# A change to a kernel

A Trainium2 kernel in Tile. Each change is traced through the code before it is run; then its result is given, and at the end why.

## The inputs

From the reference program:

~~~python
D_MODEL = 1024
BATCH = 1
SEQ = 256
DEPTH = 2
HEAD_DIM = 64
HEADS_PER_GROUP = D_MODEL // (2 * HEAD_DIM)
ATTN_GROUPS = ((128, 1), (512, 4), (2048, 16))
N_GROUPS = len(ATTN_GROUPS)
N_ATTN_HEADS = N_GROUPS * HEADS_PER_GROUP
GROUP_WIDTH = HEADS_PER_GROUP * HEAD_DIM
ATTN_OUT = GROUP_WIDTH
BLOCK = 128
REL_BUCKETS = 32
REL_MAX_DIST = 2048
NEG = -1e30
SSM_WIDTH = D_MODEL // 2
SSM_GROUP = 16
SSM_GROUPS = SSM_WIDTH // SSM_GROUP
SSM_STATE = 64
DT_MIN = 1e-3
DT_MAX = 1e-1
D_FF = 2816
QKV_COLS = 3 * N_GROUPS * GROUP_WIDTH
IN_COLS = QKV_COLS + SSM_WIDTH + 2 * D_MODEL
N_MOD = 9
EPS = 1e-6
kernel_name = "hybrid_dilated_attn_s5_macaron_adaln"
_drawn_inputs = setup_inputs
def setup_inputs(seed: int = 0) -> dict:
    key = jax.random.key(seed)
    ks = jax.random.split(key, 26)
    f32 = jnp.float32
    def nrm(k, shape, scale):
        return jax.random.normal(k, shape, f32) * scale
    G, P = SSM_GROUPS, SSM_STATE
    return {
        'x': nrm(ks[0], (BATCH, SEQ, D_MODEL), 1.0),
        'c': nrm(ks[1], (BATCH, D_MODEL), 1.0),
        'w_ada': nrm(ks[2], (DEPTH, D_MODEL, N_MOD * D_MODEL), 0.5 * D_MODEL ** -0.5),
        'b_ada': nrm(ks[3], (DEPTH, N_MOD * D_MODEL), 0.02),
        'norm_ffn1': 1.0 + nrm(ks[4], (DEPTH, D_MODEL), 0.05),
        'w_ffn1_in': nrm(ks[5], (DEPTH, D_MODEL, 2 * D_FF), D_MODEL ** -0.5),
        'w_ffn1_out': nrm(ks[6], (DEPTH, D_FF, D_MODEL), D_FF ** -0.5),
        'norm_mix': 1.0 + nrm(ks[7], (DEPTH, D_MODEL), 0.05),
        'w_in': nrm(ks[8], (DEPTH, D_MODEL, IN_COLS), D_MODEL ** -0.5),
        'rel_bias': nrm(ks[9], (REL_BUCKETS, N_ATTN_HEADS), 0.5),
        'lam_re': -0.5 + nrm(ks[10], (DEPTH, G, P), 0.01),
        'lam_im': jnp.tile(math.pi * jnp.arange(P, dtype=f32), (DEPTH, G, 1)),
        'log_dt': jax.random.uniform(ks[11], (DEPTH, G), f32, math.log(DT_MIN), math.log(DT_MAX)),
        'b_re': nrm(ks[12], (DEPTH, G, P, SSM_GROUP), (2 * SSM_GROUP) ** -0.5),
        'b_im': nrm(ks[13], (DEPTH, G, P, SSM_GROUP), (2 * SSM_GROUP) ** -0.5),
        'c_re': nrm(ks[14], (DEPTH, G, SSM_GROUP, P), SSM_STATE ** -0.5),
        'c_im': nrm(ks[15], (DEPTH, G, SSM_GROUP, P), SSM_STATE ** -0.5),
        'd_skip': nrm(ks[16], (DEPTH, G, SSM_GROUP), 1.0),
        'w_glu': nrm(ks[17], (DEPTH, SSM_WIDTH, 2 * D_MODEL), SSM_WIDTH ** -0.5),
        'w_attn_proj': nrm(ks[18], (DEPTH, ATTN_OUT, D_MODEL), ATTN_OUT ** -0.5),
        'w_out': nrm(ks[19], (DEPTH, D_MODEL, D_MODEL), D_MODEL ** -0.5),
        'norm_ffn2': 1.0 + nrm(ks[20], (DEPTH, D_MODEL), 0.05),
        'w_ffn2_in': nrm(ks[21], (DEPTH, D_MODEL, 2 * D_FF), D_MODEL ** -0.5),
        'w_ffn2_out': nrm(ks[22], (DEPTH, D_FF, D_MODEL), D_FF ** -0.5),
        'final_norm': 1.0 + nrm(ks[23], (D_MODEL,), 0.05),
    }
def setup_inputs(seed=0):
    import zlib
    import numpy as np
    out = dict(_drawn_inputs(seed))
    spreads = {}
    factors = {'b_ada': 2.945,
     'norm_ffn1': 5.343,
     'norm_mix': 7.953,
     'rel_bias': 2.725,
     'lam_re': 64.0,
     'lam_im': 56.288,
     'log_dt': 64.0,
     'b_re': 64.0,
     'b_im': 64.0,
     'c_re': 64.0,
     'c_im': 64.0,
     'norm_ffn2': 5.115}
    for name, (base, spread) in spreads.items():
        noise = np.random.default_rng([zlib.crc32(name.encode()), seed]).standard_normal(out[name].shape)
        drawn = base * np.exp(spread * noise) if base else spread * noise
        out[name] = __import__('jax').numpy.asarray(drawn.astype(out[name].dtype))
    for name, factor in factors.items():
        out[name] = (out[name] * factor).astype(out[name].dtype)
    return out
~~~

## The kernel

This version passes the check below. Parts that the changes do not touch are left out, as marked.

~~~python
import math
from contextlib import ExitStack
import numpy as np
import concourse.bass as bass
import concourse.tile as tile
from concourse import mybir
from concourse._compat import with_exitstack
F32 = mybir.dt.float32
F32R = mybir.dt.float32r
I32 = mybir.dt.int32
AF = mybir.ActivationFunctionType
ALU = mybir.AluOpType
PSUM = bass.MemoryType.PSUM
DRAM = bass.MemoryType.DRAM
D = 1024
S = 256
L = 2
DFF = 2816
# ... lines 19 to 21 left out
KC = D // 128
FC = DFF // 128
SW = 512
EPS = 1e-6
NEG = -1e30
GROUPS = ((128, 1), (512, 4), (2048, 16))
# ... lines 28 to 73 stand in the diff
    base = ctx.enter_context(tc.tile_pool(name="base", bufs=1))
    ring = ctx.enter_context(tc.tile_pool(name="ring", bufs=1))
    pp = ctx.enter_context(tc.tile_pool(name="pp", bufs=8, space=PSUM))
    dr = ctx.enter_context(tc.tile_pool(name="dr", bufs=1, space=DRAM))
    tmp = ctx.enter_context(tc.tile_pool(name="tmp", bufs=2))
    def bank(name):
        return pp.tile([128, 512], F32, tag="ps", name=name)
    pos = {u: i for i, u in enumerate(order)}
    state = {"dma": 0, "done": set(), "low": 0, "split": 0, "half": 0, "tile": 0, "ada": 0}
    raw = {}
    halves = {}
    def pump():
        while state["dma"] < len(order) and state["dma"] < state["low"] + RAW:
            kind, i = order[state["dma"]]
            t = ring.tile([128, 2048], F32, tag="raw", bufs=RAW, name="raw")
            SY.dma_start(out=t, in_=(wpk if kind == "w" else wada)[i])
            raw[(kind, i)] = t
            state["dma"] += 1
    def finish(u):
        state["done"].add(pos[u])
# ... lines 94 to 99 stand in the diff
            return
        u = ("w", i // 2)
        assert u in raw, (u, state["dma"], state["low"], order[state["low"]])
        src = raw[u][:, (i % 2) * 1024:(i % 2) * 1024 + 1024]
        hi = ring.tile([128, 8, 128], F32R, tag="hi", bufs=NHB, name="whi")
        lo = ring.tile([128, 8, 128], F32R, tag="lo", bufs=NHB, name="wlo")
        A.copy(out=hi.rearrange("p a b -> p (a b)"), in_=src)
        V.tensor_sub(out=lo.rearrange("p a b -> p (a b)"), in0=src, in1=hi.rearrange("p a b -> p (a b)"))
        halves[i] = (hi, lo)
        state["split"] += 1
# ... lines 110 to 115 stand in the diff
            split_one()
    def half():
        i = state["half"]
        look()
        assert i in halves, (i, state["split"], state["dma"], state["low"], order[state["low"]])
        state["half"] += 1
        return halves.pop(i)
    cur = [None, 0]
    def wtile():
        if cur[0] is None or cur[1] == 8:
            cur[0], cur[1] = half(), 0
        k = cur[1]
        cur[1] += 1
        return cur[0][0][:, k, :], cur[0][1][:, k, :]
    def mm3(ps, wh, wl, hh, hl, start, stop):
# ... lines 131 to 179 stand in the diff
        return s
    MU, AD, SU = ALU.mult, ALU.add, ALU.subtract
    def ts(o, i, s1, op0, s2=None, op1=None):
        if op1 is None:
            V.tensor_scalar(out=o, in0=i, scalar1=s1, scalar2=None, op0=op0)
        else:
            V.tensor_scalar(out=o, in0=i, scalar1=s1, scalar2=s2, op0=op0, op1=op1)
    def tt(o, a, b, op):
        V.tensor_tensor(out=o, in0=a, in1=b, op=op)
    def stt(o, a, s, b, op0, op1):
# ... lines 190 to 196 stand in the diff
            stat["acc"] = t
    def stat_add(k):
        if k > 0:
            V.tensor_tensor(out=stat["acc"], in0=stat["acc"], in1=stat.pop(k), op=ALU.add)
    def stat_mm():
        acc = stat["acc"]
        stat["ps"] = bank("stat")
        for t in range(2):
            T.matmul(stat["ps"][:, t:t + 1], lhsT=acc[:, 128 * t:128 * t + 128], rhs=ones[:, 0:1], start=True, stop=True)
    def rstd_start():
        ms, mh = (tmp.tile([128, 2], F32, name=n, tag=n, bufs=1) for n in ("ms", "mh"))
        i0 = tmp.tile([128, 2], I32, name="ri", tag="ri", bufs=1)
        ts(ms, stat["ps"][:, 0:2], 1.0 / D, MU, EPS, AD)
        ts(i0, ms.bitcast(I32), -0.5, MU, 1597463007.0, AD)
        ts(mh, ms, -0.5, MU)
        ys = [i0.bitcast(F32)[:, c:c + 1] for c in range(2)]
        for n in range(3):
            tn = [tmp.tile([128, 1], F32, name="rt", tag="rt", bufs=4) for c in range(2)]
            yn = [tmp.tile([128, 1], F32, name="rn", tag="rn", bufs=4) for c in range(2)]
            for c in range(2):
                stt(tn[c], ys[c], mh[:, c:c + 1], ys[c], MU, MU)
            for c in range(2):
                stt(yn[c], tn[c], 1.5, ys[c], AD, MU)
            ys = yn
        return ys
    def rstd_spread(ys):
        ps = bank("rstd")
        for t in range(2):
            T.matmul(ps[:, 128 * t:128 * t + 128], lhsT=ys[t].to_broadcast([128, 128]), rhs=ident,
                     start=True, stop=True)
        return ps[:, :S]
    def split_act(src, hi, lo):
        A.copy(out=hi, in_=src)
        V.tensor_sub(out=lo, in0=src, in1=hi)
# ... lines 231 to 237 stand in the diff
        for k in range(KC):
            a = base.tile([128, S], F32R, name=f"hh{k}", tag=f"hh{k}")
            b = base.tile([128, S], F32R, name=f"hl{k}", tag=f"hl{k}")
            t = ts_[k]
            A.activation(out=a, in_=t, func=AF.Identity, bias=shift[:, k:k + 1])
            if k + 1 < KC:
                first(k + 1)
            stt(b, t, shift[:, k:k + 1], a, AD, SU)
            hh.append(a)
            hl.append(b)
        return hh, hl
    def add_to_x(k, ps, gate):
        V.scalar_tensor_tensor(out=xs[k], in0=ps, scalar=gate[:, k:k + 1], in1=xs[k], op0=ALU.mult, op1=ALU.add)
    NLT = L * 16
    def small(name, n=NLT, dt=F32):
        return base.tile([128, n], dt, name=name)
# ... lines 254 to 259 stand in the diff
        r = pool.tile([128, n], F32, name="e1", tag="e1")
# ... lines 261 to 299 stand in the diff
            return math.ldexp(math.floor(m * 2 ** bits) / 2 ** bits, e)
# ... lines 301 to 359 stand in the diff
        eb = pool.tile([33, NG, TLEN], F32, name="eb")
        tb = pool.tile([33, 24], F32, name="tb")
        G.dma_start(out=eb, in_=emat)
        G.dma_start(out=tb, in_=tbl)
        for g in range(NG):
            ps = bank("vps")
            T.matmul(ps[:8, :TLEN], lhsT=tb[:, 8 * g:8 * g + 8], rhs=eb[:, g, :], start=True, stop=True)
# ... lines 367 to 383 left out
    rests = []
    def do_rests():
        while rests:
            rests.pop(0)()
    def run_side(gens, n=1):
        for _ in range(n):
            while gens:
                try:
                    next(gens[0])
# ... lines 393 to 541 stand in the diff
            cT = [sp.tile([128, 16, 32], F32, name="cT", tag=("qc", "qs")[i], bufs=2) for i in range(2)]
            cw = sp.tile([128, 3, 16, 32], F32, name="cw")
            G.dma_start(out=bT, in_=bmat[l])
            for i in range(2):
                G.dma_start(out=cT[i], in_=cmat[l, :, i])
            frb = fre[:, 16 * l:16 * l + 16].unsqueeze(2).to_broadcast([128, 16, 32])
            fib = fim[:, 16 * l:16 * l + 16].unsqueeze(2).to_broadcast([128, 16, 32])
            ct = sp.tile([128, 16, 32], F32, name="ct", tag="p1", bufs=1)
            G.tensor_tensor(out=cw[:, 0], in0=cT[0], in1=frb, op=MU)
            G.tensor_tensor(out=ct, in0=cT[1], in1=fib, op=MU)
            G.tensor_tensor(out=cw[:, 0], in0=cw[:, 0], in1=ct, op=SU)
            G.tensor_tensor(out=cw[:, 2], in0=cT[0], in1=fib, op=MU)
            G.tensor_tensor(out=ct, in0=cT[1], in1=frb, op=MU)
            G.tensor_tensor(out=cw[:, 2], in0=cw[:, 2], in1=ct, op=AD)
# ... lines 556 to 569 stand in the diff
                c = 16 * l + s
                f1, f2 = fhi[:, c:c + 1], flo[:, c:c + 1]
                b = sp.tile([128, S], F32, name="tb0", tag="tb0", bufs=2)
                n = sp.tile([128, S], F32, name="tb1", tag="tb1", bufs=2)
                ts(b, tvec, fsum[:, c:c + 1], MU, MAGIC, AD)
                ts(b, b, MAGIC, SU)
# ... lines 576 to 579 left out
            def tab_trig(s):
# ... lines 581 to 583 left out
                A.activation(out=tab[:, 1], in_=n, func=AF.Sin, scale=2.0 * math.pi)
                A.activation(out=ab, in_=n, func=AF.Abs)
                A.activation(out=tab[:, 0], in_=ab, func=AF.Sin, scale=-2.0 * math.pi, bias=halfpi)
                tabs[s] = tab
            ev = {}
            now = [0]
# ... lines 590 to 596 stand in the diff
            tabs, prods, yps, phases, bus, yys = {}, {}, {}, {}, {}, {}
            def ssm_in(s):
                q, jj = divmod(s, 4)
                ps = bank("bu")
                for i in range(2):
                    T.matmul(ps[:, i * S:i * S + S], lhsT=bT[32 * jj:32 * jj + 32, i, q, :],
                             rhs=uT[32 * jj:32 * jj + 32, q, :], start=True, stop=True, tile_position=(32 * jj, 0))
                bus[s] = ps
            def ssm_turn(s):
                tab = tabs[s]
                pv = bus.pop(s).rearrange("p (i t) -> p i t", i=2)
                cb = tab[:, 0].unsqueeze(1).to_broadcast([128, 2, S])
# ... lines 609 to 616 left out
            def ssm_scan(s):
                c = 16 * l + s
                tab = tabs.pop(s)
                cb = tab[:, 0].unsqueeze(1).to_broadcast([128, 2, S])
# ... lines 621 to 688 left out
            def att_t(p, qt):
                pts[p, qt] = []
                for lg, st in pr.pop((p, qt)):
                    pt = bank("pt")
# ... lines 693 to 702 left out
            def att_v(p, qt):
# ... lines 704 to 706 left out
                pb = pts.pop((p, qt))
# ... lines 708 to 738 left out
            def v_quad(b):
                t = mp.tile([128, 3, 2, 256], F32, name="vt", tag="vt", bufs=2)
                for g in range(3):
                    ps = bank("v")
                    hs = [half(), half()]
                    for tt_ in range(2):
                        o = ps[:, 256 * tt_:256 * tt_ + 256]
                        for k in range(KC):
                            a, b2 = hs[k // 4]
                            wh = a[:, 2 * (k % 4):2 * (k % 4) + 2, :].rearrange("p a b -> p (a b)")
                            wl = b2[:, 2 * (k % 4):2 * (k % 4) + 2, :].rearrange("p a b -> p (a b)")
                            sl = slice(128 * tt_, 128 * tt_ + 128)
# ... lines 751 to 756 left out
            def qk_pair(p):
                t = mp.tile([128, 6, S], F32, name="qk", tag="qk", bufs=2)
                for i in range(6):
                    ps = bank("qk")
                    wh, wl = half()
# ... lines 762 to 775 left out
            th = {}
            tslots = []
            for i in range(3):
# ... lines 779 to 785 stand in the diff
                        wh, wl = half()
                        for k in range(KC):
                            mm3(ps[:, j * S:j * S + S], wh[:, k, :], wl[:, k, :], hh[k], hl[k], k == 0, k == KC - 1)
                        tock()
# ... lines 790 to 796 stand in the diff
                for j in range(2):
                    for k in range(4):
# ... lines 799 to 805 stand in the diff
                for q in (pb, pa):
                    wh, wl = half()
                    for j in range(2):
                        for k in range(4):
                            mm3(q[:, j * S:j * S + S], wh[:, 4 * j + k, :], wl[:, 4 * j + k, :], yh[:, k], yl[:, k], k == 0, k == 3)
# ... lines 811 to 816 left out
                for j in range(2):
                    k = 2 * dp + j
                    a = base.tile([128, S], F32R, name=f"hh{k}", tag=f"hh{k}")
                    b = base.tile([128, S], F32R, name=f"hl{k}", tag=f"hl{k}")
                    split_act(th[0, dp][:, j * S:j * S + S], a, b)
                    mh.append(a)
# ... lines 823 to 828 stand in the diff
                for j in range(4):
                    mm3(pss[j][:, :S], hs[j][0][:, k, :], hs[j][1][:, k, :], mh[k], ml[k], k == 0, k == KC - 1)
            for d in range(KC):
                if d < 4:
                    ps = pss[d]
                else:
                    ps = bank("mo")
# ... lines 836 to 861 stand in the diff
def pack_layer(l, a):
    seq = []
    def cols(t, n):
        seq.append(t[:, n])
    def ffn(w_in, w_out):
# ... lines 867 to 893 left out
        for gi in range(2):
# ... lines 895 to 908 left out
    return np.concatenate(seq, axis=0)
def t5_bucket(dist):
    max_exact = 16
    d = np.maximum(dist, max_exact).astype(np.float32)
    large = max_exact + (np.log(d / max_exact) / np.log(2048 / max_exact) * (32 - max_exact)).astype(np.int32)
    large = np.minimum(large, 31)
    return np.where(dist < max_exact, dist, large).astype(np.int32)
def layouts(a):
# ... lines 917 to 941 stand in the diff
            delta = n - 255
            if delta >= 0 and delta % d == 0 and delta <= w:
                emat[int(t5_bucket(np.array(delta))), g, n] = 1.0
            else:
                emat[32, g, n] = NEG
# ... lines 947 to 964 stand in the diff
    bmat = np.zeros((L, 128, 2, 4, 128), f)
    cmat = np.zeros((L, 128, 2, 16, 32), f)
    for l in range(L):
        for i, (b, c) in enumerate(((a["b_re"], a["c_re"]), (a["b_im"], a["c_im"]))):
            for g in range(32):
                q, r = divmod(g, 8)
# ... lines 971 to 977 stand in the diff
    a = {k: np.asarray(v) for k, v in inputs.items()}
    lay = layouts(a)
    nc = bacc.Bacc("TRN2", target_bir_lowering=False, num_devices=1)
    arrays, args = {}, []
    for name, v in lay.items():
        v = np.ascontiguousarray(v)
        arrays[name] = v
        args.append(nc.dram_tensor(name, v.shape, mybir.dt.from_np(v.dtype), kind="ExternalInput").ap())
    args.append(nc.dram_tensor("out", (128, KC, S), F32, kind="ExternalOutput").ap())
# ... lines 987 to 995 left out
~~~

## The check

Each version is built for the chip and then run in the instruction-level simulator with its race detector on. The run must end, and the outputs must be finite and agree with the reference within bounds. A version can fail by a data race, a semaphore race, a deadlock, NaN or inf, wrong values, a read of memory that it has not written, or a refusal by the build. The simulator fills memory that was never written with NaN and refuses most reads of bytes that still belong to an earlier tile. Tile gives a tile its slot at its first write; tiles of one tag take their slots in the order in which the code first writes them, while other ready work may be reordered; a deadlock over slots is found when the kernel is built. The race detector takes semaphore waits and drains, with what follows from them, as order. Queue order serves between TensorE's matmuls and transposes, except in the row-tile case below; on another engine it does not order a compute instruction's write after an earlier compute instruction's read, whatever the distance. It also counts as data races, when nothing orders them, two engines on one PSUM bank and 32-partition quadrant, reads included; two matmuls from different row tiles of one tiling mode into one bank and quadrant; and two Pool instructions in which different Q7 cores both read or both write the same 16 partitions, the cores being counted from each operand's start partition. A wait on an engine's compute instruction covers its earlier compute instructions. Most reads of SBUF or PSUM bytes last written under another tensor's name are refused, padding included.

## Change 1, to the kernel above

~~~diff
--- before.py
+++ after.py
@@ -28,46 +28,39 @@
 TLEN = 512
 RAW = 4
 NHB = 5
+def spread(nw, na):
+    o = []
+    for i in range(nw):
+        o.append("w")
+        o += ["a"] * ((i + 1) * na // nw - i * na // nw)
+    return o
+ADA_IN = (12, None, 10, 4, None, 4)
+ADA_OUT = (8, None, 8, 8, None, 0)
+ADA_MIX = (None, 6, None, None, 4, None)
 def plan_units():
+    kinds = ["a"] * 8
+    for sub in range(3 * L):
+        if sub % 3 == 1:
+            kinds += ["w"] * 14 + spread(18, ADA_MIX[sub]) + ["w"] * 6
+        else:
+            kinds += ["w"] * 2 + spread(20, ADA_IN[sub]) + spread(11, ADA_OUT[sub])
+    n = {"w": 0, "a": 0}
     order = []
-    nw = [0]
-    na = [0]
-    def w(n):
-        for _ in range(n):
-            order.append(("w", nw[0]))
-            nw[0] += 1
-    def a(n):
-        for _ in range(n):
-            order.append(("a", na[0]))
-            na[0] += 1
-    a(8)
-    for sub in range(3 * L):
-        kind = "mix" if sub % 3 == 1 else "ffn"
-        last = sub == 3 * L - 1
-        if kind == "ffn":
-            w(2)
-            a(4)
-            w(4)
-            for _ in range(4):
-                if not last:
-                    a(2)
-                w(4)
-            w(11)
-        else:
-            w(2)
-            a(4)
-            w(18)
-            for _ in range(4):
-                a(2)
-                w(2)
-            w(4 + 2 + 4)
-    return order, nw[0], na[0]
+    for k in kinds:
+        order.append((k, n[k]))
+        n[k] += 1
+    return order, n["w"], n["a"]
+def ada_chunks(gi):
+    o = [(0, 0), (0, 1)] if gi == 0 else [((gi - 1) // 3, 3 * ((gi - 1) % 3) + 2)]
+    if 0 < gi < 3 * L:
+        o += [(gi // 3, 3 * (gi % 3)), (gi // 3, 3 * (gi % 3) + 1)]
+    return o
 def permutation():
     i = np.arange(S)
     s, r, a = i // 64, (i // 16) % 4, i % 16
     return 16 * a + 4 * r + s
 @with_exitstack
-def trunk(ctx, tc, xT, par, ssmp, cst, emat, tbl, wada, wpk, bmat, cmat, out):
+def trunk(ctx, tc, xT, cv, par, ssmp, cst, emat, tbl, wada, wpk, bmat, cmat, out):
     nc = tc.nc
     V, A, G, T, SY = nc.vector, nc.scalar, nc.gpsimd, nc.tensor, nc.sync
     order, NW, NA = plan_units()
@@ -94,6 +87,9 @@
         while state["low"] in state["done"]:
             state["low"] += 1
         pump()
+    def take_ada():
+        while state["low"] < len(order) and order[state["low"]][0] == "a":
+            ada_unit()
     def split_one():
         i = state["split"]
         if i >= 2 * NW:
@@ -110,6 +106,7 @@
         if i % 2:
             finish(u)
             del raw[u]
+            take_ada()
     def look():
         lim = min(state["half"] + NHB, 2 * NW)
         while state["split"] < lim and ("w", state["split"] // 2) in raw:
@@ -131,49 +128,50 @@
         T.matmul(ps, lhsT=wh, rhs=hl, start=start, stop=False)
         T.matmul(ps, lhsT=wh, rhs=hh, start=False, stop=False)
         T.matmul(ps, lhsT=wl, rhs=hh, start=False, stop=stop)
-    cs = base.tile([128, 640], F32, name="cs")
-    prm = base.tile([128, 216], F32, name="prm")
+    cs = base.tile([128, 512], F32, name="cs")
+    prm = base.tile([128, 208], F32, name="prm")
     ssp = base.tile([128, 96], F32, name="ssp")
+    cb = base.tile([128, D], F32, name="cb")
     xt = base.tile([128, KC, S], F32, name="xt")
     xs = [xt[:, k, :] for k in range(KC)]
-    SY.dma_start(out=prm, in_=par)
-    SY.dma_start(out=cs, in_=cst)
+    SY.dma_start(out=cb, in_=bass.AP(tensor=cv.tensor, offset=cv.offset, ap=[[0, 128], [1, D]]))
+    SY.dma_start(out=ssp, in_=ssmp)
     pump()
     SY.dma_start(out=xt, in_=xT)
-    G.dma_start(out=ssp, in_=ssmp)
+    SY.dma_start(out=cs, in_=cst)
+    SY.dma_start(out=prm, in_=par)
     ones = cs[:, 0:128]
     ident = cs[:, 128:256]
-    anti = cs[:, 256:384]
-    tvec = cs[:, 384:640]
+    tvec = cs[:, 256:512]
     norms = [prm[:, 8 * i:8 * i + 8] for i in range(7)]
     bada = [prm[:, 56 + 72 * l:56 + 72 * l + 72] for l in range(L)]
-    cvec = prm[:, 200:208]
-    dskip = prm[:, 208:216]
+    dskip = prm[:, 200:208]
+    A.activation(out=cb, in_=cb, func=AF.Silu)
     halfpi = base.tile([128, 1], F32, name="halfpi")
     V.memset(halfpi, math.pi / 2)
-    cz = base.tile([128, KC, 32], F32, name="cz")
-    V.memset(cz, 0.0)
-    A.activation(out=cz[:, :, 0:1], in_=cvec.unsqueeze(2), func=AF.Silu)
-    def ada_block(m, b, bias):
-        ps = bank("ada")
-        for h in range(2):
-            u = ("a", state["ada"])
-            state["ada"] += 1
-            w = raw.pop(u)
-            for j in range(4):
-                T.matmul(ps[32 * j:32 * j + 32, :], lhsT=cz[:, 4 * h + j, :], rhs=w[:, 512 * j:512 * j + 512],
-                         start=h == 0, stop=h == 1)
-            finish(u)
-        ev = tmp.tile([128, 4, 128], F32, name="adaev", tag="adaev", bufs=2)
-        A.copy(out=ev.rearrange("p a b -> p (a b)"), in_=ps)
-        def rest():
-            pt = bank("adat")
-            for j in range(4):
-                T.transpose(pt[:, 128 * j:128 * j + 128], ev[:, j, :], ident)
-            V.tensor_reduce(out=m[:, 4 * b:4 * b + 4], in_=pt.rearrange("p (r j z) -> p r j z", r=4, j=4)[:, :, :, 0],
-                            op=ALU.add, axis=mybir.AxisListType.X)
-            V.tensor_add(out=m[:, 4 * b:4 * b + 4], in0=m[:, 4 * b:4 * b + 4], in1=bias)
-        return rest
+    mod = {}
+    agrp = {"gi": 0, "c": 0, "m": None}
+    def ada_unit():
+        u = ("a", state["ada"])
+        state["ada"] += 1
+        w = raw.pop(u)
+        gi = agrp["gi"]
+        if agrp["c"] == 0:
+            agrp["m"] = base.tile([128, 24], F32, name="mods", tag="mods", bufs=3)
+        m = agrp["m"]
+        for j in range(2):
+            c = agrp["c"]
+            wj = w[:, D * j:D * j + D]
+            V.tensor_tensor_reduce(out=wj, in0=wj, in1=cb, scale=1.0, scalar=0.0, op0=ALU.mult, op1=ALU.add,
+                                   accum_out=m[:, c:c + 1])
+            agrp["c"] += 1
+        finish(u)
+        chunks = ada_chunks(gi)
+        if agrp["c"] == 8 * len(chunks):
+            for n, (l, j) in enumerate(chunks):
+                V.tensor_add(out=m[:, 8 * n:8 * n + 8], in0=m[:, 8 * n:8 * n + 8], in1=bada[l][:, 8 * j:8 * j + 8])
+            mod[gi] = m
+            agrp["gi"], agrp["c"] = gi + 1, 0
     def scale_of(sc, norm):
         s = base.tile([128, 8], F32, name="nscale", tag="nscale", bufs=2)
         V.scalar_tensor_tensor(out=s, in0=sc, scalar=1.0, in1=norm, op0=ALU.add, op1=ALU.mult)
@@ -190,7 +188,7 @@
         V.scalar_tensor_tensor(out=o, in0=a, scalar=s, in1=b, op0=op0, op1=op1)
     stat = {}
     def stat_sq(k):
-        t = tmp.tile([128, S], F32, name="sq", tag="sqa" if k == 0 else "sh", bufs=1 if k == 0 else 2)
+        t = tmp.tile([128, S], F32, name="sq", tag="sqa" if k == 0 else "sh", bufs=1 if k == 0 else 3)
         A.activation(out=t, in_=xs[k], func=AF.Square)
         stat[k] = t
         if k == 0:
@@ -231,7 +229,7 @@
     def h_tiles(r, scale, shift):
         hh, hl, ts_ = [], [], []
         def first(k):
-            t = tmp.tile([128, S], F32, name="hn", tag="sh", bufs=2)
+            t = tmp.tile([128, S], F32, name="hn", tag="sh", bufs=3)
             stt(t, xs[k], scale[:, k:k + 1], r, MU, MU)
             ts_.append(t)
         first(0)
@@ -254,6 +252,17 @@
     MAGIC = 12582912.0
     LN2H = float(np.float32(0.693359375))
     LN2L = math.log(2.0) - 0.693359375
+    def gts(o, i, s1, op0, s2=None, op1=None):
+        if op1 is None:
+            G.tensor_scalar(out=o, in0=i, scalar1=s1, scalar2=None, op0=op0)
+        else:
+            G.tensor_scalar(out=o, in0=i, scalar1=s1, scalar2=s2, op0=op0, op1=op1)
+    def gtt(o, a, b, op):
+        G.tensor_tensor(out=o, in0=a, in1=b, op=op)
+    def gstt(o, a, s, b, op0, op1):
+        t = base.tile([128, NLT], F32, name="gst", tag="gst", bufs=2)
+        gts(t, a, s, op0)
+        gtt(o, t, b, op1)
     def emit_exp(o, x, pool):
         n = NLT
         k = pool.tile([128, n], F32, name="e0", tag="e0")
@@ -261,39 +270,36 @@
         p = pool.tile([128, n], F32, name="e2", tag="e2")
         ki = pool.tile([128, n], I32, name="e3", tag="e3")
         k2 = pool.tile([128, n], F32, name="e4", tag="e4")
-        ts(r, x, -200.0, ALU.max, 200.0, ALU.min)
-        ts(k, r, 1.0 / math.log(2.0), MU, MAGIC, AD)
-        ts(k, k, MAGIC, SU)
-        stt(r, k, -LN2H, r, MU, AD)
-        stt(r, k, -LN2L, r, MU, AD)
+        gts(r, x, -200.0, ALU.max, 200.0, ALU.min)
+        gts(k, r, 1.0 / math.log(2.0), MU, MAGIC, AD)
+        gts(k, k, MAGIC, SU)
+        gstt(r, k, -LN2H, r, MU, AD)
+        gstt(r, k, -LN2L, r, MU, AD)
         cf = [1.0 / math.factorial(i) for i in range(9)]
-        ts(p, r, cf[8], MU, cf[7], AD)
+        gts(p, r, cf[8], MU, cf[7], AD)
         for i in range(6, -1, -1):
-            tt(p, p, r, MU)
-            ts(p, p, cf[i], AD)
-            if i % 3 == 0:
-                yield
-        ts(k2, k, 0.5, MU, MAGIC, AD)
-        ts(k2, k2, MAGIC, SU)
-        ts(k2, k2, -126.0, ALU.max, 127.0, ALU.min)
-        tt(k, k, k2, SU)
-        ts(k, k, -126.0, ALU.max, 127.0, ALU.min)
+            gtt(p, p, r, MU)
+            gts(p, p, cf[i], AD)
+        gts(k2, k, 0.5, MU, MAGIC, AD)
+        gts(k2, k2, MAGIC, SU)
+        gts(k2, k2, -126.0, ALU.max, 127.0, ALU.min)
+        gtt(k, k, k2, SU)
+        gts(k, k, -126.0, ALU.max, 127.0, ALU.min)
         for kk in (k2, k):
-            ts(kk, kk, 127.0, AD, 8388608.0, MU)
-            V.tensor_copy(out=ki, in_=kk)
-            tt(p, p, ki.bitcast(F32), MU)
-            yield
-        V.tensor_copy(out=o, in_=p)
+            gts(kk, kk, 127.0, AD, 8388608.0, MU)
+            G.tensor_copy(out=ki, in_=kk)
+            gtt(p, p, ki.bitcast(F32), MU)
+        G.tensor_copy(out=o, in_=p)
     lre, lim, ldt = ssp[:, 0:32], ssp[:, 32:64], ssp[:, 64:96]
     fhi, flo, fsum, mag, fre, fim = (small(n) for n in ("fhi", "flo", "fsum", "mag", "fre", "fim"))
     def ssm_params(pool):
         def tl(nm):
             return pool.tile([128, NLT], F32, name=nm, tag=nm)
         dt, ang, k, t, rem, s2, c2, u = (tl(n) for n in ("p0", "p1", "p2", "p3", "p4", "p5", "p6", "p7"))
-        yield from emit_exp(dt, ldt, pool)
-        tt(t, lre, dt, MU)
-        yield from emit_exp(mag, t, pool)
-        tt(ang, lim, dt, MU)
+        emit_exp(dt, ldt, pool)
+        gtt(t, lre, dt, MU)
+        emit_exp(mag, t, pool)
+        gtt(ang, lim, dt, MU)
         tp = 2.0 * math.pi
         def trunc(v, bits):
             m, e = math.frexp(v)
@@ -301,59 +307,51 @@
         P1 = trunc(tp, 12)
         P2 = trunc(tp - P1, 12)
         P3 = tp - P1 - P2
-        ts(k, ang, 1.0 / tp, MU, MAGIC, AD)
-        ts(k, k, MAGIC, SU)
-        stt(rem, k, -P1, ang, MU, AD)
-        stt(u, k, -P2, rem, MU, AD)
-        stt(u, k, -P3, u, MU, AD)
-        yield
-        ts(t, u, 4096.0 / tp, MU, MAGIC, AD)
-        ts(fhi, t, MAGIC, SU, 1.0 / 4096.0, MU)
-        stt(rem, fhi, -P1, rem, MU, AD)
-        tt(t, k, fhi, AD)
-        stt(rem, t, -P2, rem, MU, AD)
-        stt(rem, t, -P3, rem, MU, AD)
-        yield
-        ts(flo, rem, 1.0 / tp, MU)
-        tt(fsum, fhi, flo, AD)
-        ts(t, fsum, math.pi, MU)
-        tt(u, t, t, MU)
+        gts(k, ang, 1.0 / tp, MU, MAGIC, AD)
+        gts(k, k, MAGIC, SU)
+        gstt(rem, k, -P1, ang, MU, AD)
+        gstt(u, k, -P2, rem, MU, AD)
+        gstt(u, k, -P3, u, MU, AD)
+        gts(t, u, 4096.0 / tp, MU, MAGIC, AD)
+        gts(fhi, t, MAGIC, SU, 1.0 / 4096.0, MU)
+        gstt(rem, fhi, -P1, rem, MU, AD)
+        gtt(t, k, fhi, AD)
+        gstt(rem, t, -P2, rem, MU, AD)
+        gstt(rem, t, -P3, rem, MU, AD)
+        gts(flo, rem, 1.0 / tp, MU)
+        gtt(fsum, fhi, flo, AD)
+        gts(t, fsum, math.pi, MU)
+        gtt(u, t, t, MU)
         sc = [(-1.0) ** i / math.factorial(2 * i + 1) for i in range(8)]
         cc = [(-1.0) ** i / math.factorial(2 * i) for i in range(9)]
-        ts(s2, u, sc[7], MU, sc[6], AD)
+        gts(s2, u, sc[7], MU, sc[6], AD)
         for i in range(5, -1, -1):
-            tt(s2, s2, u, MU)
-            ts(s2, s2, sc[i], AD)
-            if i % 3 == 0:
-                yield
-        tt(s2, s2, t, MU)
-        ts(c2, u, cc[8], MU, cc[7], AD)
+            gtt(s2, s2, u, MU)
+            gts(s2, s2, sc[i], AD)
+        gtt(s2, s2, t, MU)
+        gts(c2, u, cc[8], MU, cc[7], AD)
         for i in range(6, -1, -1):
-            tt(c2, c2, u, MU)
-            ts(c2, c2, cc[i], AD)
-            if i % 3 == 0:
-                yield
-        tt(c2, c2, s2, MU)
-        tt(s2, s2, s2, MU)
-        tt(s2, s2, mag, MU)
-        tt(c2, c2, mag, MU)
-        ts(c2, c2, 2.0, MU)
-        ts(t, mag, -1.0, AD)
-        stt(t, s2, -2.0, t, MU, AD)
-        yield
-        tt(u, lre, lre, MU)
-        tt(k, lim, lim, MU)
-        tt(u, u, k, AD)
+            gtt(c2, c2, u, MU)
+            gts(c2, c2, cc[i], AD)
+        gtt(c2, c2, s2, MU)
+        gtt(s2, s2, s2, MU)
+        gtt(s2, s2, mag, MU)
+        gtt(c2, c2, mag, MU)
+        gts(c2, c2, 2.0, MU)
+        gts(t, mag, -1.0, AD)
+        gstt(t, s2, -2.0, t, MU, AD)
+        gtt(u, lre, lre, MU)
+        gtt(k, lim, lim, MU)
+        gtt(u, u, k, AD)
         V.reciprocal(out=u, in_=u)
-        yield
-        tt(k, t, lre, MU)
-        tt(rem, c2, lim, MU)
-        tt(k, k, rem, AD)
-        tt(fre, k, u, MU)
-        tt(k, c2, lre, MU)
-        tt(rem, t, lim, MU)
-        tt(k, k, rem, SU)
-        tt(fim, k, u, MU)
+        gtt(k, t, lre, MU)
+        gtt(rem, c2, lim, MU)
+        gtt(k, k, rem, AD)
+        gtt(fre, k, u, MU)
+        gtt(k, c2, lre, MU)
+        gtt(rem, t, lim, MU)
+        gtt(k, k, rem, SU)
+        gtt(fim, k, u, MU)
     biasd = dr.tile([NH // 2, 128, 2, 640], F32, name="biasd")
     wd = dr.tile([24, TLEN], F32, name="wd")
     def bias_prep(pool):
@@ -393,149 +391,154 @@
                     break
                 except StopIteration:
                     gens.pop(0)
-    def rows_of(gi):
-        if gi == 0:
-            return [(0, 0, 2)]
-        s = gi - 1
-        l, j = divmod(s, 3)
-        o = [(l, 3 * j + 2, 1)]
-        if s + 1 < 3 * L:
-            l2, j2 = divmod(s + 1, 3)
-            o.append((l2, 3 * j2, 2))
-        return o
-    mod = {}
-    def ada_group(gi):
-        m = base.tile([128, 24], F32, name="mods", tag="mods", bufs=3)
-        todo = [(l, 8 * j + 4 * i) for l, j, n in rows_of(gi) for i in range(2 * n)]
-        for b, (l, c) in enumerate(todo):
-            rests.append(ada_block(m, b, bada[l][:, c:c + 4]))
-            yield b
-        do_rests()
-        mod[gi] = m
-        yield "done"
-    def gate_of(sub, f):
+    def gate_of(sub):
         g = base.tile([128, 8], F32, name="gate", tag="gate", bufs=2)
-        V.tensor_scalar(out=g, in0=mod[sub + 1][:, 0:8], scalar1=f, scalar2=None, op0=MU)
+        ts(g, mod[sub + 1][:, 0:8], 0.5, MU)
         return g
     def pre_of(sub):
         m = mod[sub]
         o = 0 if sub == 0 else 8
         return scale_of(m[:, o + 8:o + 16], norms[sub]), m[:, o:o + 8]
-    def drive(gen, n):
-        for _ in range(n):
-            next(gen)
-    pend = []
-    def flush():
-        while pend:
-            pend.pop(0)()
-    def after_x(k):
+    def make_next(sub, pool):
+        if sub == 3 * L:
+            return None
+        scale, shift = pre_of(sub)
+        z = pool.tile([128, KC, 2, S + 2], F32R, name="z")
+        sh2 = shift.unsqueeze(2).to_broadcast([128, KC, 2])
+        A.copy(out=z[:, :, 0, S:S + 2], in_=sh2)
+        tt(z[:, :, 1, S:S + 2], sh2, z[:, :, 0, S:S + 2], SU)
+        return scale, shift, z
+    def z_act(k, nx):
+        if nx and k < KC - 1:
+            A.activation(out=nx[2][:, k, 0, :S], in_=xs[k], func=AF.Copy, scale=nx[0][:, k:k + 1])
+        stat_sq(k)
+        if nx and k == KC - 1:
+            A.activation(out=nx[2][:, k, 0, :S], in_=xs[k], func=AF.Copy, scale=nx[0][:, k:k + 1])
+    def z_dve(k, nx):
+        stat_add(k)
+        if nx:
+            stt(nx[2][:, k, 1, :S], xs[k], nx[0][:, k:k + 1], nx[2][:, k, 0, :S], MU, SU)
+    def after_x(k, nx):
         if k > 0:
-            stat_sq(k - 1)
+            z_act(k - 1, nx)
         if k > 1:
-            stat_add(k - 2)
+            z_dve(k - 2, nx)
         if k == KC - 1:
-            stat_sq(k)
-            stat_add(k - 1)
-            stat_add(k)
-            pend.append(stat_mm)
+            z_act(k, nx)
+            z_dve(k - 1, nx)
+            z_dve(k, nx)
     side = []
-    def tick(n=1):
-        do_rests()
-        run_side(side, n)
+    def tick():
+        while side:
+            try:
+                next(side[0])
+                break
+            except StopIteration:
+                side.pop(0)
+    def first_block(nx):
+        scale, shift, z = nx
+        hs = [half() for _ in range(4)]
+        pss = [bank("b1") for _ in range(4)]
+        if z is None:
+            rs = r0
+            hh, hl = h_tiles(rs, scale, shift)
+        for k in range(KC):
+            for j in range(4):
+                if z is None:
+                    mm3(pss[j][:, :S], hs[j][0][:, k, :], hs[j][1][:, k, :], hh[k], hl[k], k == 0, k == KC - 1)
+                else:
+                    mm3(pss[j][:, :S + 2], hs[j][0][:, k, :], hs[j][1][:, k, :], z[:, k, 0, :], z[:, k, 1, :],
+                        k == 0, k == KC - 1)
+            if z is not None and k == 1:
+                stat_mm()
+                ys = rstd_start()
+            if z is not None and k == 4:
+                rps = rstd_spread(ys)
+                rs = tmp.tile([128, S], F32, name="rs", tag="rs", bufs=1)
+                A.copy(out=rs, in_=rps)
+                hh, hl = h_tiles(rs, scale, shift)
+        look()
+        return pss, rs, hh, hl
+    def first_out(ps, rs):
+        t = tmp.tile([128, S], F32, name="fo", tag="sh", bufs=3)
+        b = tmp.tile([128, 1], F32, name="fb", tag="fb", bufs=4)
+        tt(t, ps[:, :S], rs, MU)
+        V.tensor_copy(out=b, in_=ps[:, S:S + 1])
+        return t, b
     prep_ctx = ExitStack()
     prep = prep_ctx.enter_context(tc.tile_pool(name="prep", bufs=1))
-    g0 = ada_group(0)
-    drive(g0, 2)
+    ssm_params(prep)
+    for n in range(4):
+        ada_unit()
     for k in range(KC):
         stat_sq(k)
         stat_add(k - 1)
+        if k % 2 == 1:
+            ada_unit()
     stat_add(KC - 1)
-    drive(g0, 1)
-    do_rests()
     stat_mm()
     ys0 = rstd_start()
-    drive(g0, 1)
     r0 = rstd_spread(ys0)
-    drive(g0, 1)
     def bias_side():
         yield from bias_prep(prep)
-        yield from ssm_params(prep)
         for h in range(NH):
             o = prep.tile([128, 640], F32, name="bh", tag="bh", bufs=2)
             for g in range(NG):
                 bias_head(prep, g, h, o)
             G.dma_start(out=biasd[h // 2, :, h % 2, :], in_=o)
             yield
-    bs = bias_side()
-    def norm_gap(ag):
-        drive(ag, 1)
-        flush()
-        ys = rstd_start()
-        drive(ag, 1)
-        return rstd_spread(ys)
-    def ffn_sub(sub, first):
-        last = sub == 3 * L - 1
-        ag = ada_group(sub + 1)
-        scale, shift = pre_of(sub)
-        look()
-        r = r0 if first else norm_gap(ag)
-        hh, hl = h_tiles(r, scale, shift)
-        if last:
-            drive(ag, 1)
-        with tc.tile_pool(name=f"ffn{sub}", bufs=1, reuse_waits="tile") as fp:
-            ah, al = [], []
-            hs = [half() for _ in range(4)]
-            pss = [bank("in") for _ in range(4)]
-            for k in range(KC):
-                for j in range(4):
-                    mm3(pss[j][:, :S], hs[j][0][:, k, :], hs[j][1][:, k, :], hh[k], hl[k], k == 0, k == KC - 1)
-            if first:
-                drive(ag, 2)
-            for p in range(FC // 2):
-                sl = fp.tile([128, 2, S], F32, name="sl", tag="sl", bufs=2)
-                mu = fp.tile([128, 2, S], F32, name="mu", tag="mu", bufs=2)
-                a = fp.tile([128, 2, S], F32R, name=f"ah{p}")
-                b = fp.tile([128, 2, S], F32R, name=f"al{p}")
-                if p == 0:
-                    for j in range(2):
+    def ffn_sub(sub, nx, close):
+        pss, rs, hh, hl = first_block(nx)
+        close()
+        fctx = ExitStack()
+        fp = fctx.enter_context(tc.tile_pool(name=f"ffn{sub}", bufs=1, reuse_waits="tile"))
+        ah, al = [], []
+        for p in range(FC // 2):
+            sl = fp.tile([128, 2, S], F32, name="sl", tag="sl", bufs=2)
+            mu = fp.tile([128, 2, S], F32, name="mu", tag="mu", bufs=2)
+            a = fp.tile([128, 2, S], F32R, name=f"ah{p}")
+            b = fp.tile([128, 2, S], F32R, name=f"al{p}")
+            if p == 0:
+                for j in range(2):
+                    if nx[2] is None:
                         A.activation(out=sl[:, j], in_=pss[j][:, :S], func=AF.Silu)
                         V.tensor_mul(out=mu[:, j], in0=sl[:, j], in1=pss[2 + j][:, :S])
-                else:
-                    pa, pb = bank("pa"), bank("pb")
-                    for q in (pa, pb):
-                        for j in range(2):
-                            wh, wl = half()
-                            for k in range(KC):
-                                mm3(q[:, j * S:j * S + S], wh[:, k, :], wl[:, k, :], hh[k], hl[k], k == 0, k == KC - 1)
-                            tick()
-                    A.activation(out=sl.rearrange("p a b -> p (a b)"), in_=pa, func=AF.Silu)
-                    V.tensor_mul(out=mu.rearrange("p a b -> p (a b)"), in0=sl.rearrange("p a b -> p (a b)"), in1=pb)
-                split_act(mu.rearrange("p a b -> p (a b)"), a.rearrange("p a b -> p (a b)"), b.rearrange("p a b -> p (a b)"))
-                ah += [a[:, 0], a[:, 1]]
-                al += [b[:, 0], b[:, 1]]
-                if not last and p in (2, 4, 6, 8):
-                    drive(ag, 1)
-            if not last:
-                drive(ag, 1)
-            gate = gate_of(sub, 0.5)
-            for d in range(KC):
-                ps = bank("fo")
-                for k in range(FC):
-                    wh, wl = wtile()
-                    mm3(ps[:, :S], wh, wl, ah[k], al[k], k == 0, k == FC - 1)
-                    if k == 8:
-                        flush()
-                    if k % 8 == 7:
+                    else:
+                        t, c = first_out(pss[j], rs)
+                        A.activation(out=sl[:, j], in_=t, func=AF.Silu, bias=c)
+                        t, c = first_out(pss[2 + j], rs)
+                        stt(mu[:, j], t, c, sl[:, j], AD, MU)
+            else:
+                pa, pb = bank("pa"), bank("pb")
+                for q in (pa, pb):
+                    for j in range(2):
+                        wh, wl = half()
+                        for k in range(KC):
+                            mm3(q[:, j * S:j * S + S], wh[:, k, :], wl[:, k, :], hh[k], hl[k], k == 0, k == KC - 1)
                         tick()
-                add_to_x(d, ps[:, :S], gate)
-                after_x(d)
-    def mix_sub(sub, l):
-        ag = ada_group(sub + 1)
-        scale, shift = pre_of(sub)
-        look()
-        r = norm_gap(ag)
-        hh, hl = h_tiles(r, scale, shift)
-        with tc.tile_pool(name=f"mix{sub}", bufs=1, reuse_waits="tile") as mp:
+                A.activation(out=sl.rearrange("p a b -> p (a b)"), in_=pa, func=AF.Silu)
+                V.tensor_mul(out=mu.rearrange("p a b -> p (a b)"), in0=sl.rearrange("p a b -> p (a b)"), in1=pb)
+            split_act(mu.rearrange("p a b -> p (a b)"), a.rearrange("p a b -> p (a b)"), b.rearrange("p a b -> p (a b)"))
+            ah += [a[:, 0], a[:, 1]]
+            al += [b[:, 0], b[:, 1]]
+        gate = gate_of(sub)
+        nxt = make_next(sub + 1, fp)
+        for d in range(KC):
+            ps = bank("fo")
+            for k in range(FC):
+                wh, wl = wtile()
+                mm3(ps[:, :S], wh, wl, ah[k], al[k], k == 0, k == FC - 1)
+                if k % 8 == 7:
+                    tick()
+            add_to_x(d, ps[:, :S], gate)
+            after_x(d, nxt)
+        return nxt, fctx.close
+    def mix_sub(sub, l, nx, close):
+        pss, rs, hh, hl = first_block(nx)
+        close()
+        mctx = ExitStack()
+        mp = mctx.enter_context(tc.tile_pool(name=f"mix{sub}", bufs=1, reuse_waits="tile"))
+        if True:
             sctx = ExitStack()
             sp = sctx.enter_context(tc.tile_pool(name=f"ssm{sub}", bufs=1, reuse_waits="tile"))
             bT = sp.tile([128, 2, 4, 128], F32, name="bT")
@@ -556,14 +559,10 @@
             G.tensor_scalar(out=cw[:, 1], in0=cw[:, 0], scalar1=-1.0, scalar2=None, op0=MU)
             G.tensor_scalar(out=cw[:, 2], in0=cw[:, 2], scalar1=-1.0, scalar2=None, op0=MU)
             uT = sp.tile([128, 4, S], F32, name="uT")
-            hs = [half() for _ in range(4)]
-            pss = [bank("u") for _ in range(4)]
-            for k in range(KC):
-                for j in range(4):
-                    mm3(pss[j][:, :S], hs[j][0][:, k, :], hs[j][1][:, k, :], hh[k], hl[k], k == 0, k == KC - 1)
             for j in range(4):
-                A.copy(out=uT[:, j, :].rearrange("p (a r s) -> p s r a", a=16, r=4),
-                       in_=pss[j][:, :S].rearrange("p (s r a) -> p s r a", s=4, r=4))
+                t, c = first_out(pss[j], rs)
+                A.activation(out=uT[:, j, :].rearrange("p (a r s) -> p s r a", a=16, r=4),
+                             in_=t.rearrange("p (s r a) -> p s r a", s=4, r=4), func=AF.Identity, bias=c)
             yh = mp.tile([128, 4, S], F32R, name="yh")
             yl = mp.tile([128, 4, S], F32R, name="yl")
             def tab_phase(s):
@@ -590,7 +589,6 @@
             def at(slot, fn, *args):
                 ev.setdefault(slot, []).append((fn, args))
             def tock():
-                do_rests()
                 for fn, args in ev.pop(now[0], ()):
                     fn(*args)
                 now[0] += 1
@@ -779,7 +777,6 @@
                 big = mp.tile([128, 3, 512], F32, name="thb", tag="qk" if i else "vt", bufs=2)
                 tslots += [big[:, n] for n in range(3)]
             for dp in range(4):
-                drive(ag, 1)
                 for gi in range(2):
                     ps = bank("gt")
                     for j in range(2):
@@ -790,7 +787,6 @@
                     t = tslots.pop(0)
                     A.activation(out=t, in_=ps, func=AF.Tanh, scale=0.5)
                     th[gi, dp] = t
-            drive(ag, 1)
             for dp in range(4):
                 ps = bank("ap")
                 wh, wl = half()
@@ -799,7 +795,7 @@
                         mm3(ps[:, j * S:j * S + S], wh[:, 4 * j + k, :], wl[:, 4 * j + k, :], oh[:, k], ol[:, k], k == 0, k == 3)
                 stt(th[0, dp], th[0, dp], 1.0, ps, AD, MU)
                 tock()
-            gate = gate_of(sub, 0.5)
+            gate = gate_of(sub)
             mh, ml = [], []
             for dp in range(4):
                 pa, pb = bank("ga"), bank("gb")
@@ -823,6 +819,7 @@
                     ml.append(b)
             assert not ev
             sctx.close()
+            nxt = make_next(sub + 1, mctx.enter_context(tc.tile_pool(name=f"z{sub}", bufs=1, reuse_waits="tile")))
             hs = [half() for _ in range(4)]
             pss = [bank("mo") for _ in range(4)]
             for k in range(KC):
@@ -836,26 +833,29 @@
                     wh, wl = half()
                     for k in range(KC):
                         mm3(ps[:, :S], wh[:, k, :], wl[:, k, :], mh[k], ml[k], k == 0, k == KC - 1)
-                        if k == 3:
-                            flush()
                 add_to_x(d, ps[:, :S], gate)
-                after_x(d)
+                after_x(d, nxt)
+        return nxt, mctx.close
+    side.append(bias_side())
+    nx, close = (*pre_of(0), None), lambda: None
     for l in range(L):
+        nx, close = ffn_sub(3 * l, nx, close)
+        while side:
+            tick()
         if l == 0:
-            side.append(bs)
-        ffn_sub(3 * l, l == 0)
-        if l == 0:
-            while side:
-                tick()
-            prep_ctx.close()
-        mix_sub(3 * l + 1, l)
-        ffn_sub(3 * l + 2, False)
-    flush()
+            done = close
+            def close():
+                done()
+                prep_ctx.close()
+        nx, close = mix_sub(3 * l + 1, l, nx, close)
+        nx, close = ffn_sub(3 * l + 2, nx, close)
+    stat_mm()
     r = rstd_spread(rstd_start())
     for k in range(KC):
         stt(xs[k], xs[k], norms[6][:, k:k + 1], r, MU, MU)
         if k % 2:
             SY.dma_start(out=out[:, k - 1:k + 1, :], in_=xt[:, k - 1:k + 1, :])
+    close()
 def tiles(w):
     k, n = w.shape
     return w.reshape(k // 128, 128, n // 128, 128).transpose(0, 2, 1, 3)
@@ -917,25 +917,23 @@
     f = np.float32
     perm = permutation()
     xT = a["x"][0][perm].T.reshape(KC, 128, S).transpose(1, 0, 2)
-    par = np.zeros((128, 216), f)
+    par = np.zeros((128, 208), f)
     nm = [a["norm_ffn1"], a["norm_mix"], a["norm_ffn2"]]
     for s in range(6):
         par[:, 8 * s:8 * s + 8] = nm[s % 3][s // 3].reshape(8, 128).T
     par[:, 48:56] = a["final_norm"].reshape(8, 128).T
     for l in range(L):
         par[:, 56 + 72 * l:56 + 72 * l + 72] = a["b_ada"][l].reshape(72, 128).T
-    par[:, 200:208] = a["c"][0].reshape(8, 128).T
     for l in range(L):
-        par[:, 208 + 4 * l:212 + 4 * l] = a["d_skip"][l].reshape(4, 128).T
+        par[:, 200 + 4 * l:204 + 4 * l] = a["d_skip"][l].reshape(4, 128).T
     ssmp = np.zeros((128, 96), f)
     for l in range(L):
         for i, v in enumerate((a["lam_re"][l], a["lam_im"][l], np.repeat(a["log_dt"][l][:, None], 64, axis=1))):
             ssmp[:, 32 * i + 16 * l:32 * i + 16 * l + 16] = v.reshape(16, 128).T
-    cst = np.zeros((128, 640), f)
+    cst = np.zeros((128, 512), f)
     cst[:, 0:128] = 1.0
     cst[:, 128:256] = np.eye(128)
-    cst[:, 256:384] = np.eye(128)[::-1]
-    cst[:, 384:640] = np.arange(S)
+    cst[:, 256:512] = np.arange(S)
     emat = np.zeros((33, NG, TLEN), f)
     for g, (w, d) in enumerate(GROUPS):
         for n in range(TLEN):
@@ -947,18 +945,9 @@
     tbl = np.concatenate([a["rel_bias"], np.ones((1, 24), f)], axis=0)
     wada = []
     for gi in range(3 * L + 1):
-        chunks = [(0, 0), (0, 1)] if gi == 0 else []
-        if gi:
-            l, j = divmod(gi - 1, 3)
-            chunks.append((l, 3 * j + 2))
-            if gi < 3 * L:
-                l, j = divmod(gi, 3)
-                chunks += [(l, 3 * j), (l, 3 * j + 1)]
-        for l, j in chunks:
-            w = a["w_ada"][l][:, 1024 * j:1024 * j + 1024]
-            for b in range(2):
-                wb = w[:, 512 * b:512 * b + 512].reshape(2, 4, 128, 512).transpose(0, 2, 1, 3).reshape(2, 128, 2048)
-                wada.append(wb)
+        for l, j in ada_chunks(gi):
+            w = a["w_ada"][l][:, 1024 * j:1024 * j + 1024].T.reshape(4, 2, 128, 1024).transpose(0, 2, 1, 3)
+            wada.append(w.reshape(4, 128, 2048))
     wada = np.concatenate(wada, axis=0)
     wp = np.concatenate([pack_layer(l, a) for l in range(L)], axis=0)
     wpk = wp.reshape(-1, 16, 128, 128).transpose(0, 2, 1, 3).reshape(-1, 128, 2048)
@@ -971,7 +960,7 @@
                 gl = g % 2
                 bmat[l, 16 * r:16 * r + 16, i, q, 64 * gl:64 * gl + 64] = b[l, g].T
                 cmat[l, 64 * gl:64 * gl + 64, i, g // 2, 16 * gl:16 * gl + 16] = c[l, g].T
-    return dict(xT=xT, par=par, ssmp=ssmp, cst=cst, emat=emat, tbl=tbl, wada=wada, wpk=wpk, bmat=bmat, cmat=cmat)
+    return dict(xT=xT, cv=a["c"], par=par, ssmp=ssmp, cst=cst, emat=emat, tbl=tbl, wada=wada, wpk=wpk, bmat=bmat, cmat=cmat)
 def kernel(**inputs):
     import concourse.bacc as bacc
     from concourse.bass_utils import run_bass_kernel_spmd
~~~

### Trace

1. The diff in order.
 - `plan_units` becomes `spread` with quota tables, and `ada_chunks` is added.
 - `take_ada` runs adaLN units from the odd `split_one`.
 - `cs` shrinks to 512 columns and `prm` to 208. `cb` [128,1024] is new. `cz`, `ada_block` and `ada_group` go. `ada_unit` uses `V.tensor_tensor_reduce` into `mods`.
 - Tag `sh` goes from 2 to 3 slots.
 - `emit_exp` and `ssm_params` move to Pool, with tag `gst`.
 - `make_next`, `z_act`, `z_dve`, `first_block` and `first_out` multiply the first four blocks with unnormalised `z`, and the norm is applied afterwards.
 - Pools become ExitStacks closed after the next `first_block`.
 - Host layouts follow: `cv`, `par`, `cst`, `wada`.

2. Unit counts. Group 0 has 2 chunks, which is 16 columns or 8 units. Groups 1 to 5 have 12 units each and group 6 has 4, so 72 in all. The plan gives 8 + (12+8) + 6 + (10+8) + (4+8) + 4 + (4+0) = 72. The weights are 2+20+11 = 33 per ffn and 14+18+6 = 38 per mix, as before (2+4+16+11 and 2+18+8+10).

3. Is each `mod[sub + 1]` ready at `gate_of(sub)`? Sub 0 input: 12 units finish group 1. Its output adds 8 to group 2. Mix 1 adds 6, so group 2 is full and group 3 has 2. Sub 2 adds 10 to group 3, then 8 to group 4. Sub 3 adds 4 and then 8 to group 5. Sub 4 adds 4. Sub 5 adds 4, which is group 6. For the ffn, `spread(20, n)` puts its last `a` directly after the 22nd weight unit. The input part takes 4 + 10*4 = 44 halves, so `half()` 43 has split unit 21 and `take_ada` has run.

4. The tightest case is sub 4. `spread(18, 4)` places `a` after i = 4, 8, 13, 17, so the fourth follows weight unit 14+18 = 32, whose halves are 62 and 63. Before `gate_of(4)` the halves taken are 4 + 12 (v) + 24 (qk) + 16 (gates) + 4 (ap) = 60, counting two `v_quad` and four `qk_pair`; with 8 + 8 after them this gives 76 = 2*38. The last call, `half()` 59, runs `look()` with `lim = 59 + 5 = 64`, which splits through 63. Unit 31 finishes, `take_ada` runs, and `mod[5]` is set. The margin is zero, but the count holds.

5. Can `raw.pop(u)` miss? `a` units are consumed as soon as `low` reaches them, and `finish` pumps to `low + RAW`. The unit at `low` is therefore always loaded. At the start four units are loaded, and 4 + 4 calls of `ada_unit` cover the 8 first ones. After that `low` = 8 and order[8:12] is four `w`. No assert fires.

6. Values of `ada_unit`. `wada` is transposed to output rows, and `reshape(4, 2, 128, 1024).transpose(0, 2, 1, 3)` gives unit u, half j the output block 2u+j, so column `c` = 2u+j. The bias slice `8*j` has the same order. `cb` holds silu(c) on every partition from a step-0 DRAM source; the Trainium skill allows a source to repeat. The in-place product overwrites only the ring tile before `finish`, and the refill is a new tile that waits for its release. All operands are SBUF fp32.

7. `mods` has 3 slots. Group 3 takes the slot of `mod[0]`, whose last read is the first `h_tiles`. Group 4 starts in the output part of sub 2, after `mod[1]` was last read in `first_block` of sub 1. Group 5 starts in sub 3, after `mod[2]`. None is still needed.

8. Is every byte of `z` written? Columns S:S+2 are written for both halves at once in `make_next`. `after_x` calls `z_act` for k-1 at k = 1..7, then 7; `z_dve` gets 0..5, 6, 7. So [:, k, 0, :S] and [:, k, 1, :S] are full for k = 0..7. The matmul covers 258 columns, 1032 bytes, inside one 2 KiB bank. Columns 256 and 257 give W·shift and the others W·(scale·x). `first_out` multiplies by rs and takes column S as bias; since rs varies by token only, this equals W·(scale·x·rs + shift).

9. Does `first_block` deadlock? Four halves are held and `half()` 3 splits up to index 7. Indices 5, 6 and 7 want the slots of 0, 1 and 2, whose matmuls are emitted later. Those matmuls need `z`, or in sub 0 the `hh` tiles built by `h_tiles`. Neither needs halves 5 to 7 or raw tiles behind them. The splits are unready, so the ready ACT and DVE work of `h_tiles` may be placed first. For `z`, the first four tiles need nothing but earlier data. `look()` comes after the last matmul. No cycle forms.

10. PSUM: four `b1` banks plus `stat` and `rstd` make 6 of 8, each a separate bank. `stat_mm` at k = 1 reads `acc` after all eight squares. `rps` is copied to `rs`, so its bank is released. In sub 0 `r0` stays in a bank through `h_tiles`, leaving seven others.

11. Tag `sh`: at the end of `after_x` squares 5, 6, 7 may be live, three slots. `h_tiles` holds two; `first_out` tiles are read shortly afterwards. `sqa` is rewritten at the next d = 1, after `stat_mm` has read it.

12. Pool arithmetic: all operands are SBUF and start at partition 0, so each core keeps its own 16 partitions. `gstt` rounds the product to fp32, then adds, in the order of the old instruction. The exponent integers are at most 254·2^23, below 2^31. The one `V.reciprocal` is ordered by Tile. `gst` with two slots has each tile read by the very next instruction.

13. Pools: `done()` closes ffn0 and then `prep`, the reverse of opening. In mix, `sctx` closes before the z pool opens, and `mctx` closes both after the next `first_block`. The z reads precede that close.

14. Space in sub 0: ring 73,728; base about 33,500; ffn 53,248 + z 16,512; tmp about 5,500. That is near 182,500 of about 212,800 bytes, leaving about 30 KB for `prep`, of which 11.4 KB is `eb`, `tb` and `bh` and the rest is partly unprinted. The mix total cannot be formed.

15. Names: `cb` inside `ssm_turn` and `ssm_scan` is local, so `ada_unit` keeps the outer one. `anti` is gone; its possible users among the left-out lines cannot be seen. `tvec` at 256:512 matches `cst`, and `dskip` at 200:208 matches `par`. The `layouts` key order matches the `trunk` signature.

16. Weighing: no fault was reached. The riskiest new access is `mod[5]` in `gate_of(4)`, closed by `lim = min(state["half"] + NHB, 2 * NW)` giving 64. Next come the held halves in `first_block`, closed by step 9. What remains is unseen space and builder acceptance of the new reduce. The forecast is a pass.

Verdict before the run: it passes the check (chance of passing: 77 in 100).

### Result

The version deadlocked.

~~~text
DeadlockException: Deadlock detected!
Tile whi_392 (needed by I-394, InstTensorCopy from kernel.py::102) is waiting for a slot of tag 'hi' of pool 'ring' (bufs=5); all of that tag's slots are held by whi_368, whi_372, whi_378, whi_382, whi_388.
Tile raw_396 (needed by I-397, InstDMACopy from kernel.py::82) is waiting for a slot of tag 'raw' (without tag= or offset=, a tile's tag is its name) of pool 'ring' (bufs=4); all of that tag's slots are held by raw_315, raw_325, raw_376, raw_386.
If the tiles on a line above must be live at the same time, raise bufs= for their tag or give some of them another tag.
  line 976, in kernel: with tile.TileContext(nc) as tc:
~~~

## Trying a fix

`whi_392` is split 5; `whi_368` to `whi_388` are splits 0 to 4 in all five slots. `raw_396`, pumped when split 5 finishes its unit, waits behind it. In sub 0 `first_block` calls `half()` four times, so `look()` emits splits 5 to 7 before `h_tiles`. Slot 0 needs matmuls that read `hh` and `hl`, whose ACT and Vector writes stand behind those splits; likely they are not placed past a split that lacks its slot. The change moved `h_tiles` there. In the `z` branch `rstd_start`, the `rs` copy and `h_tiles` also follow such splits, with `rstd_spread` ahead of the releasing matmuls. One repair is to emit only splits with free or earlier-released slots. Withholding look-ahead cures both branches; hoisting `h_tiles` cures one.

~~~diff
--- before.py
+++ after.py
@@ -112,7 +112,8 @@
         while state["split"] < lim and ("w", state["split"] // 2) in raw:
             split_one()
-    def half():
+    def half(ahead=True):
         i = state["half"]
-        look()
+        if ahead:
+            look()
         assert i in halves, (i, state["split"], state["dma"], state["low"], order[state["low"]])
         state["half"] += 1
@@ -438,5 +439,6 @@
     def first_block(nx):
         scale, shift, z = nx
-        hs = [half() for _ in range(4)]
+        look()
+        hs = [half(False) for _ in range(4)]
         pss = [bank("b1") for _ in range(4)]
         if z is None:
~~~

From half h, one `look()` stops at h+5, so splits through h+4 exist and the four takes find their entries. The slot of h+4 comes from h-1, already used. Splits from h+5 follow the last matmul through the existing final `look()`, so no norm work stands behind them. Unit totals stay, and `mod[5]` still arrives at half 59. Unseen space and a later slot or builder fault, hidden until now, remain the risk; a pass is more likely than not. Chance of passing: 71 in 100.

The patched version passed the check.

The patched version passed, so the stop in sub 0 is gone; it was not run on a chip. The patch cures the fault for the check and keeps the change's order of work. It gives up splitting halves h+5 to h+7 ahead of the block's matmuls. That the `z` branch needed it is not shown. The `mo` block still takes four looking-ahead halves, but only TensorE work stands before its release.

## Why change 1 failed

Before the change `h_tiles` stood ahead of the four `half()` calls. A split that waited for its slot then needed nothing but TensorE work to be released. The rule that decides the case is that under `tc.manual_schedule()`, in which this kernel is traced, each engine keeps its written order: the splits written before the release of a slot must fit the slots of their tag, or the release must need no later work on the engines of the waiting writes. The message does not name what holds `h_tiles` back; likely the slot-waiting copy holds the later ACT work behind it.

On a chip. The build stops while the instructions are being ordered, so no program exists and nothing reaches a chip.

The trace in hindsight. Step 9 visited the right place and counted correctly: splits to index 7, with 5, 6 and 7 wanting the slots of 0, 1 and 2. It then closed on "the ready ACT and DVE work of `h_tiles` may be placed first". That relied on a reordering that `tc.manual_schedule()` rules out.

The diff showed the difference. The old `ffn_sub` has the same four-`half()` comprehension, but `hh, hl = h_tiles(r, scale, shift)` stands before it. The new code puts the `h_tiles` activations, on the same engine as the waiting `A.copy`, between the splits and the matmuls. Step 9 did tell the `z` blocks from sub 0, but it drew no consequence from the difference. With `z` the block's own matmuls read tiles already written, while in sub 0 every one of them needs the later ACT and DVE work. Step 9 also left out that in a `z` block `rstd_spread(ys)` stands among those matmuls and needs DVE work written after the splits. The message stops in sub 0, and the patched version changed both branches at once, so no run shows whether that would have blocked too.

Step 16 inherits the error. It ranks `mod[5]` as the riskiest access, although the held halves had an actual excess of three over the five slots. The unit counts of steps 2 to 4 recount correctly.

To carry over. When a change moves the producers of a matmul's operands behind prefetching calls, count the slots those calls ask for before the first release. If they exceed `bufs`, check whether the release needs later work on the engine of the waiting write, and under `tc.manual_schedule()` do not rely on the scheduler to reorder it.
